# A change to a kernel

A Trainium2 kernel in Tile. Each change is traced through the code before it is run; then its result is given, and at the end why.

## The inputs

From the reference program:

~~~python
D_MODEL = 1024
BATCH = 1
SEQ = 2048
DEPTH = 1
HEAD_DIM = 64
MIX_WIDTH = D_MODEL
FOX_HEADS = (MIX_WIDTH // 2) // HEAD_DIM
SWA_Q_HEADS = (MIX_WIDTH // 2) // HEAD_DIM
SWA_KV_HEADS = 2
SWA_GROUP = SWA_Q_HEADS // SWA_KV_HEADS
WINDOW = 128
Q_BLOCK = 128
ROPE_THETA = 10000.0
RMS_EPS = 1e-6
FOX_W = FOX_HEADS * HEAD_DIM
SWA_W = SWA_Q_HEADS * HEAD_DIM
SWA_KV_W = SWA_KV_HEADS * HEAD_DIM
IN_SIZES = (FOX_W, FOX_W, FOX_W, FOX_HEADS, FOX_W, SWA_W, SWA_KV_W, SWA_KV_W, SWA_W)
IN_WIDTH = FOX_W * 4 + FOX_HEADS + SWA_W * 2 + SWA_KV_W * 2
kernel_name = "hybrid_fox_swa_sink_parallel_heads"
_drawn_inputs = setup_inputs
def setup_inputs(seed: int = 0) -> dict:
    key = jax.random.key(seed)
    ks = jax.random.split(key, 12)
    x = jax.random.normal(ks[0], (BATCH, SEQ, D_MODEL), jnp.float32)
    c = jax.random.normal(ks[1], (BATCH, D_MODEL), jnp.float32)
    positions = jnp.broadcast_to(jnp.arange(SEQ, dtype=jnp.int32)[None, :], (BATCH, SEQ))
    w_ada = jax.random.normal(ks[2], (DEPTH, D_MODEL, 3 * D_MODEL), jnp.float32) * (0.5 * D_MODEL ** -0.5)
    b_ada = jax.random.normal(ks[3], (DEPTH, 3 * D_MODEL), jnp.float32) * 0.02
    g_pre = 1.0 + 0.1 * jax.random.normal(ks[4], (DEPTH, D_MODEL), jnp.float32)
    w_in = jax.random.normal(ks[5], (DEPTH, D_MODEL, IN_WIDTH), jnp.float32) * D_MODEL ** -0.5
    b_fgate = jax.random.uniform(ks[6], (DEPTH, FOX_HEADS), jnp.float32, 1.0, 4.0)
    sinks = jax.random.normal(ks[7], (DEPTH, SWA_Q_HEADS), jnp.float32)
    w_out = jax.random.normal(ks[8], (DEPTH, MIX_WIDTH, D_MODEL), jnp.float32) * MIX_WIDTH ** -0.5
    g_post = 1.0 + 0.1 * jax.random.normal(ks[9], (DEPTH, D_MODEL), jnp.float32)
    return {"x": x, "c": c, "positions": positions, "w_ada": w_ada, "b_ada": b_ada,
            "g_pre": g_pre, "w_in": w_in, "b_fgate": b_fgate, "sinks": sinks,
            "w_out": w_out, "g_post": g_post}
def setup_inputs(seed=0):
    import zlib
    import numpy as np
    out = dict(_drawn_inputs(seed))
    spreads = {}
    factors = {'sinks': 8.0}
    for name, (base, spread) in spreads.items():
        noise = np.random.default_rng([zlib.crc32(name.encode()), seed]).standard_normal(out[name].shape)
        drawn = base * np.exp(spread * noise) if base else spread * noise
        out[name] = __import__('jax').numpy.asarray(drawn.astype(out[name].dtype))
    for name, factor in factors.items():
        out[name] = (out[name] * factor).astype(out[name].dtype)
    return out
~~~

## The kernel

This version passes the check below. Parts that the changes do not touch are left out, as marked.

~~~python
import math
from contextlib import ExitStack
import concourse.bass as bass
import concourse.tile as tile
from concourse import mybir
from concourse.bass_isa import ReduceOp
from concourse.masks import make_identity
from concourse._compat import with_exitstack
F32 = mybir.dt.float32
F32R = mybir.dt.float32r
F16 = mybir.dt.float16
BF16 = mybir.dt.bfloat16
I32 = mybir.dt.int32
AF = mybir.ActivationFunctionType
ALU = mybir.AluOpType
AX = mybir.AxisListType
P = 128
S = 2048
D = 1024
KT = D // P
NB = S // P
CH = 512
NCH = S // CH
HALF = 1024
EPS = 1e-6
PS_SCALE = 2.0 ** -25
NEG = -1.0e30
VB = P + 8
LIFT = 10.0 * math.log(2.0)
LIFT_A = 3.0 * math.log(2.0)
XA, XB, XC = 2.0 ** 15, 2.0 ** 6, 2.0 ** -5
XM, XR, VW = 66, 69, 129
TWO_PI = 2.0 * math.pi
OFF_QA, OFF_KA, OFF_VA, OFF_FA, OFF_ZA = 0, 512, 1024, 1536, 1544
OFF_QB, OFF_KB, OFF_VB, OFF_ZB = 2056, 2568, 2696, 2824
# ... lines 36 to 52 left out
):
    nc = tc.nc
    V, A, G, PE, SP = nc.vector, nc.scalar, nc.gpsimd, nc.tensor, nc.sync
    xs, os_ = x[0], out[0]
    w_ada0, w_in0, w_out0 = w_ada[0], w_in[0], w_out[0]
    DRAM = bass.MemoryType.DRAM
    PSUM = bass.MemoryType.PSUM
    dram = ctx.enter_context(tc.tile_pool(name="dram", bufs=1, space=DRAM))
    bkx = ExitStack()
    ps_bk = bkx.enter_context(tc.tile_pool(name="ps_bk", bufs=1, space=PSUM, reuse_waits="tile"))
    psx = ExitStack()
    ps_x = psx.enter_context(tc.tile_pool(name="ps_x", bufs=5, space=PSUM, reuse_waits="tile"))
    const = ctx.enter_context(tc.tile_pool(name="const", bufs=1))
    small = ctx.enter_context(tc.tile_pool(name="small", bufs=4))
    o_d = [dram.tile([CH, D], F32, name=f"o_d{t}") for t in range(NCH)]
    z_d = dram.tile([KT, P, S], F32, name="z_d")
    cs_d = dram.tile([32, S], F32, name="cs_d")
    sn_d = dram.tile([2, 32, S], F32, name="sn_d")
    mx_d = [dram.tile([P, 1], F32, name=f"mx_d{n}") for n in range(3)]
    gg_d = dram.tile([P, D], F32, name="gg_d")
    def sm(n, tag):
        return small.tile([P, n], F32, tag=tag, name=tag)
    def pow2_floor(dst, src, bits_tag):
        t = sm(1, bits_tag)
        V.tensor_scalar(t[:], src, 1.0e-30, None, op0=ALU.max)
        V.tensor_scalar(dst.bitcast(I32), t[:].bitcast(I32), 0x7F800000, None, op0=ALU.bitwise_and)
    def rsqrt_mean(dst, ss, n):
        v = sm(n, "rs_v")
        V.tensor_scalar(v[:], ss, 1.0 / D, EPS, op0=ALU.mult, op1=ALU.add)
        y = sm(n, "rs_y")
        h = small.tile([P, n], I32, tag="rs_h", name="rs_h")
        V.tensor_scalar(h[:], v[:].bitcast(I32), 1, None, op0=ALU.logical_shift_right)
        V.tensor_scalar(y[:].bitcast(I32), h[:], -1, 0x5F3759DF, op0=ALU.mult, op1=ALU.add)
        for it in range(3):
            t = sm(n, "rs_t")
            V.tensor_tensor(t[:], y[:], y[:], op=ALU.mult)
            V.tensor_tensor(t[:], t[:], v[:], op=ALU.mult)
            V.tensor_scalar(t[:], t[:], -0.5, 1.5, op0=ALU.mult, op1=ALU.add)
            y2 = dst if it == 2 else sm(n, "rs_y")
            V.tensor_tensor(y2[:], y[:], t[:], op=ALU.mult)
            y = y2
    right = ExitStack()
    hpool = right.enter_context(tc.tile_pool(name="hpool", bufs=1, side="right"))
    wpool = right.enter_context(tc.tile_pool(name="wpool", bufs=2, side="right"))
    wpq = right.enter_context(tc.tile_pool(name="wpq", bufs=1, side="right"))
    mxp = right.enter_context(tc.tile_pool(name="mxp", bufs=3, side="right"))
    early = ExitStack()
    def early_pool(name, bufs):
        return early.enter_context(tc.tile_pool(name=name, bufs=bufs, side="right", reuse_waits="tile"))
    xin, hst, vbw = early_pool("xin", 5), early_pool("hst", 3), early_pool("vbw", 1)
    swx = ExitStack()
    swc = swx.enter_context(tc.tile_pool(name="swc", bufs=1))
    hT = [hpool.tile([P, 2, KT, CH], F16, name=f"hT{i}") for i in range(NCH)]
    cosT = swc.tile([P, S], F32, name="cosT")
    sinT = swc.tile([P, S], F32, name="sinT")
    pH = const.tile([P, 1], F32, name="pH")
    Gp = const.tile([P, KT], F32, name="Gp")
    Shp = const.tile([P, KT], F32, name="Shp")
    ident = const.tile([P, P], F32, name="ident")
    identb = const.tile([P, P], BF16, name="identb")
    identh = const.tile([P, P], F16, name="identh")
    dmaskT = const.tile([P, P], BF16, name="dmaskT")
    lift = const.tile([P, 1], F32, name="lift")
    pfl = const.tile([P, 1], F32, name="pfl")
    csum = const.tile([P, 8, NB], F32, name="csum")
    dmask = const.tile([P, P], BF16, name="dmask")
    triu = const.tile([P, P], F32, name="triu")
    ones = const.tile([P, P], F32, name="ones")
    sil = const.tile([P, KT], F32, name="sil")
    kf = const.tile([P, 1], F32, name="kf")
    bmask = const.tile([P, 2 * P], F32, name="bmask")
    bfg = const.tile([P, 8], F32, name="bfg")
    snk = const.tile([P, 8], F32, name="snk")
    def kappa(pw, name):
        kap = const.tile([P, 1], F32, name=f"kap_{name}")
        V.tensor_scalar(kap[:], pw[:], pH[:], 0.125, op0=ALU.mult, op1=ALU.mult)
        return kap
    bk = [ps_bk.tile([P, CH], F32, name=f"bk{n}") for n in range(3)]
    held, order_ = set(), [0, 1, 2]
    def bank(hold=False):
        n = next(n for n in order_ if n not in held)
        order_.remove(n)
        order_.append(n)
        if hold:
            held.add(n)
        return n
    def release(n):
        held.discard(n)
        order_.remove(n)
        order_.append(n)
    late = []
    def after(n, f):
        late.append([n, f])
    def tick():
        now = [f for n, f in late if n <= 1]
        late[:] = [[n - 1, f] for n, f in late if n > 1]
        for f in now:
            f()
    wq = {}
    kaps_seen = []
    def w_load(key, pieces):
        width = VB if key == "vb" else P
        raw = (vbw if key == "vb" else wpool).tile([P, KT, width], F32, tag="wraw", name=f"wr_{key}")
        o = 0
        for col0, n in pieces:
            G.dma_start(raw[:, :, o:o + n], w_in0[:, col0:col0 + n].rearrange("(k p) n -> p k n", p=P))
            o += n
        wq[key] = [raw]
    def w_max(key):
        mx = sm(1, "w_mx")
        V.tensor_reduce(mx[:], wq[key][0][:], axis=AX.XY, op=ALU.max, apply_absolute_value=True)
        md = mx_d[len(kaps_seen) % 3]
        kaps_seen.append(key)
        G.dma_start(md[:], mx[:])
        wq[key].append(md)
    def w_back(key):
        mxr = mxp.tile([P, P], F32, tag="mxr", name="mxr")
        G.dma_start(mxr[:], wq[key].pop().rearrange("p o -> (p o)").partition_broadcast(P))
        wq[key].append(mxr)
    def w_split(key, floor):
        raw, mxr = wq[key]
# ... lines 174 to 184 left out
        whl = pool.tile([P, 2, KT, width], F16, tag="whl", name=f"wh_{key}")
# ... lines 186 to 189 left out
    scl, isc, czs, facs, kaps = {}, {}, {}, {}, {}
    def col(name):
        return const.tile([P, 1], F32, name=name)
# ... lines 193 to 214 left out
    def pieces(key):
        kind, j = key[:2], int(key[2:] or 0)
        if kind == "vb":
            return [(OFF_VB, P), (OFF_FA, 8)]
        if kind == "qk":
            return [(OFF_QA + j * 64, 64), (OFF_KA + j * 64, 64)]
        return [({"qb": OFF_QB, "kb": OFF_KB, "va": OFF_VA, "za": OFF_ZA, "zb": OFF_ZB}[kind] + j * P, P)]
    def proj_units(key, ci, evac):
        st_ = {}
        def unit(k):
            if k == 0:
                st_[0] = bank(True)
            whl, ps = wq[key], bk[st_[0]][:]
            for n, (a, b) in enumerate(((0, 0), (0, 1), (1, 0))):
                PE.matmul(ps, whl[:, a, k, :], hT[ci][:, b, k, :],
                          start=(k == 0 and n == 0), stop=(k == KT - 1 and n == 2))
            if k == KT - 1:
                evac(ps, lambda: release(st_[0]))
        return [lambda k=k: unit(k) for k in range(KT)]
    def value_units(key, ci, dst):
        st_ = {}
        def unit(n_):
            if n_ == 0:
                st_[0] = bank(True)
# ... lines 239 to 248 left out
                def low():
                    for h in range(2):
                        V.scalar_tensor_tensor(lo[:, :, h], pv4[:, :, h], PS_SCALE, hi[:, :, h],
                                               op0=ALU.mult, op1=ALU.subtract)
                    release(st_[0])
                after(2, low)
        return [lambda n=n: unit(n) for n in range(8)]
    def evac_z(kt, key, ci):
        def evac(ps, free):
            t = op_.tile([P, CH], F32, tag="tz", name="tz")
            def mul():
                V.scalar_tensor_tensor(t[:], t[:], 1.0, ps, op0=ALU.add, op1=ALU.mult)
                free()
                G.dma_start(z_d[kt, :, ci * CH:(ci + 1) * CH], t[:])
            after(1, lambda: A.activation(t[:], ps, AF.Tanh, scale=czs[key][:]))
            after(2, mul)
        return evac
    xt, rstd = {}, {}
    def load_x(t):
        xt[t] = xin.tile([P, D], F32, tag="xt", name=f"xt{t}")
        SP.dma_start(xt[t][:], xs[t * P:(t + 1) * P, :])
    def squares(ci):
        rstd[ci] = sm(4, "ss"), sm(4, "rst")
        for u in range(4):
            junk = hst.tile([P, D], BF16, tag="junk", name="junk", bufs=1)
            A.activation(junk[:], xt[ci * 4 + u][:], AF.Square, accum_out=rstd[ci][0][:, u:u + 1])
    def normal(ci):
        ss, rst = rstd.pop(ci)
        rsqrt_mean(rst, ss[:], 4)
        for u in range(4):
            t = ci * 4 + u
            V.tensor_scalar(xt[t][:], xt[t][:], rst[:, u:u + 1], None, op0=ALU.mult)
    def turn_x(ci, k):
        px = ps_x.tile([P, CH], F32, tag="x", name="px")
        for u in range(4):
            PE.transpose(px[:, u * P:(u + 1) * P], xt[ci * 4 + u][:, k * P:(k + 1) * P], ident[:])
        hf = hst.tile([P, CH], F32, tag="hf", name="hf")
        def split():
            V.tensor_copy(hT[ci][:, 0, k, :], hf[:])
            V.tensor_tensor(hT[ci][:, 1, k, :], hf[:], hT[ci][:, 0, k, :], op=ALU.subtract)
        after(1, lambda: A.activation(hf[:], px[:], AF.Identity, scale=Gp[:, k:k + 1], bias=Shp[:, k:k + 1]))
        after(2, split)
    start = ExitStack()
    st = start.enter_context(tc.tile_pool(name="start", bufs=1, reuse_waits="tile"))
    wad = start.enter_context(tc.tile_pool(name="wad", bufs=8, reuse_waits="tile"))
    with tc.manual_schedule():
        rows = st.tile([P, P], F32, name="rows")
        posi = st.tile([P, CH], I32, name="posi")
        ifr = st.tile([P, 1], F32, name="ifr")
# ... lines 298 to 304 left out
        def load_ada(half, k):
            wa[half, k] = wad.tile([P, D], F32, tag="wa", name=f"wa{half}{k}")
            SP.dma_start(wa[half, k][:], w_ada0[k * P:(k + 1) * P, half * D:(half + 1) * D])
# ... lines 308 to 322 left out
        cols = st.tile([P, 40], F32, name="cols")
        V.tensor_copy(cols[:], bk[0][:, :40])
        th = st.tile([P, KT], F32, name="th")
        A.activation(th[:], cols[:, 0:8], AF.Tanh, scale=0.5)
        hc = st.tile([P, KT], F32, name="hc")
# ... lines 328 to 338 left out
        zero = st.tile([P, 2 * P], F32, name="zero")
        V.memset(zero[:], 0.0)
        bm1 = st.tile([P, 2 * P], F32, name="bm1")
        G.affine_select(bm1[:], zero[:], [[-1, 2 * P]], ALU.is_ge, NEG, base=P, channel_multiplier=1)
        G.affine_select(bmask[:], bm1[:], [[1, 2 * P]], ALU.is_ge, NEG, base=-1, channel_multiplier=-1)
        dm32 = st.tile([P, P], F32, name="dm32")
        G.affine_select(dm32[:], zero[:, :P], [[-1, P]], ALU.is_ge, NEG, base=0, channel_multiplier=1)
        dm32t = st.tile([P, P], F32, name="dm32t")
        G.affine_select(dm32t[:], zero[:, :P], [[1, P]], ALU.is_ge, NEG, base=0, channel_multiplier=-1)
        G.affine_select(triu[:], ones[:], [[1, P]], ALU.is_ge, 0.0, base=0, channel_multiplier=-1)
        ang = st.tile([P, CH], F32, name="ang")
        kh = st.tile([P, CH], F32, name="kh")
        kl = st.tile([P, CH], F32, name="kl")
        V.tensor_copy(ang[:], posi[:])
        V.tensor_scalar(ang[:], ang[:], ifr[:], None, op0=ALU.mult)
        MAGIC = 1.5 * 2.0 ** 23
# ... lines 355 to 360 left out
        for _ in range(3):
# ... lines 362 to 369 left out
        PI_IN = 3.1415925
        V.tensor_scalar(ang[:], ang[:], PI_IN, -PI_IN, op0=ALU.min, op1=ALU.max)
        sp_ = st.tile([P, CH], F32, name="sp_")
        sn_ = st.tile([P, CH], F32, name="sn_")
        cs_ = st.tile([P, CH], F32, name="cs_")
# ... lines 375 to 389 left out
        acc = st.tile([P, D], F32, name="acc")
# ... lines 391 to 404 left out
        def col8(name):
            return st.tile([P, KT], F32, name=name)
# ... lines 407 to 418 left out
        bmx = st.tile([P, 1], F32, name="bmx")
        V.tensor_reduce(bmx[:], bnd[:], axis=AX.X, op=ALU.max)
        PE.transpose(bk[0][0:1, 0:P], bmx[:], ident[:])
        bm = st.tile([1, 1], F32, name="bm")
# ... lines 423 to 425 left out
        ipH = st.tile([P, 1], F32, name="ipH")
# ... lines 427 to 444 left out
    def open_fox():
        early.close()
        fxv = right.enter_context(tc.tile_pool(name="fxv", bufs=1, side="right", reuse_waits="tile"))
        vt = fx["vt"] = fxv.tile([P, NB, 8, VW], F16, name="vt")
        lk = fx["lk"] = fxv.tile([P, NB, XR], F16, name="lk")
        fx["lq"] = [fxv.tile([P, 4, XR], F16, name=f"lq{n}") for n in range(2)]
# ... lines 451 to 457 left out
    def va_units(j, ci):
        rows_ = slice(4 * ci, 4 * ci + 4)
        heads = slice(2 * j, 2 * j + 2)
        return value_units(f"va{j}", ci, lambda: (fx["vt"][:, rows_, heads, 0:64], fx["vt"][:, rows_, heads, 65:VW]))
    swa = ExitStack()
    def swa_pool(name, bufs, **kw):
        return swa.enter_context(tc.tile_pool(name=name, bufs=bufs, reuse_waits="tile", **kw))
    op_ = swa_pool("op", 3)
    onp = swa_pool("onp", 4)
    stp = swa_pool("stp", 2)
# ... lines 468 to 473 left out
    fl = fap.tile([P, NB, 8], F32, name="fl")
    kst = [kvp.tile([P, 2, S], F16, name=f"kst{g}") for g in range(2)]
    vb = kvp.tile([P, NB, 2, P], F16, name="vb")
    def evac_rope(ci, finish, pool):
        cols_ = slice(ci * CH, (ci + 1) * CH)
        def evac(ps, free):
            qf = swt.tile([P, CH], F32, tag="qf", name="qf")
            qs = swt.tile([P, CH], F32, tag="qs", name="qs")
            qc = op_.tile([P, CH], F32, tag="tz", name="qc")
            stg = pool.tile([P, 2, CH], F16, tag="st", name="stb")
            def copy():
                A.activation(qf[:], ps, AF.Copy, scale=PS_SCALE)
                for r in range(4):
                    SP.dma_start(qs[32 * r:32 * r + 32, :], qf[32 * (r ^ 1):32 * (r ^ 1) + 32, :])
            def cos():
                V.scalar_tensor_tensor(qc[:], ps, PS_SCALE, cosT[:, cols_], op0=ALU.mult, op1=ALU.mult)
                free()
            def low():
                V.tensor_tensor(stg[:, 1, :], qc[:], stg[:, 0, :], op=ALU.subtract)
                finish(stg)
            after(1, copy)
            after(2, cos)
            after(5, lambda: G.tensor_tensor(qs[:], qs[:], sinT[:, cols_], op=ALU.mult))
            after(6, lambda: V.tensor_tensor(qc[:], qc[:], qs[:], op=ALU.add))
            after(7, lambda: A.activation(stg[:, 0, :], qc[:], AF.Copy))
            after(8, low)
        return evac
    def kb_units(ci):
        cols_ = slice(ci * CH, (ci + 1) * CH)
        def finish(stg):
            for g in range(2):
                for h in range(2):
                    SP.dma_start(kst[g][64 * h:64 * h + 64, :, cols_], stg[64 * g:64 * g + 64, :, :])
        return proj_units("kb", ci, evac_rope(ci, finish, stp))
    def vb_units(ci):
        st_ = {}
        def unit(n_):
            u = n_ // 2
            if n_ % 4 == 0:
# ... lines 513 to 522 left out
                def high():
                    for h in range(2):
                        A.activation(vb[:, t0:t0 + 2, h, 0:64], ps2[:, :, 64 * h:64 * h + 64], AF.Copy, scale=PS_SCALE)
                def low():
                    for h in range(2):
                        V.scalar_tensor_tensor(vb[:, t0:t0 + 2, h, 64:128], ps2[:, :, 64 * h:64 * h + 64], PS_SCALE,
                                               vb[:, t0:t0 + 2, h, 0:64], op0=ALU.mult, op1=ALU.subtract)
                    V.scalar_tensor_tensor(fl[:, t0:t0 + 2, :], ps2[:, :, P:VB], kf[:],
                                           bfg[:].unsqueeze(1).broadcast_to([P, 2, 8]), op0=ALU.mult, op1=ALU.add)
                    release(n)
# ... lines 533 to 535 left out
    def gates():
        nf = fap.tile([P, NB, 8], F32, name="nf")
        V.tensor_scalar(nf[:], fl[:], -1.0, None, op0=ALU.mult)
        na = fap.tile([P, NB, 8], F32, name="na")
        V.tensor_tensor(na[:], fl[:], nf[:], op=ALU.min)
        def logs():
            A.activation(na[:], na[:], AF.Exp)
            A.activation(na[:], na[:], AF.Ln, bias=1.0)
        def sums():
# ... lines 545 to 549 left out
            cm = fap.tile([P, 2, NB, 8], F32, name="cm")
            V.tensor_copy(cm[:].rearrange("p a t h -> p (a t h)"), pc[:, 0:2 * P])
            tot = fap.tile([P, 8], F32, name="tot")
            V.memset(tot[:], 0.0)
            def add4(t0):
                for t in range(t0, t0 + 4):
                    V.tensor_tensor(csum[:, :, t], cm[:, 0, t, :], tot[:], op=ALU.add)
                    V.tensor_tensor(tot[:], tot[:], cm[:, 1, t, :], op=ALU.add)
# ... lines 558 to 562 left out
    def qb_units(j, ci):
        def finish(stg):
            ab[j, ci] = stg
        return proj_units(f"qb{j}", ci, evac_rope(ci, finish, abp))
    class Window:
        def __init__(self, j, i):
            self.j, self.i, self.g = j, i, j // 2
            self.k0 = max(i - 1, 0)
            self.w = (i + 1 - self.k0) * P
            self.nk = self.w // P
        def scores(self):
            w, i = self.w, self.i
            self.pss = ps_s.tile([P, 2, CH], F32, tag="s", name="pss")
            q, qo = ab[self.j, i // 4], (i % 4) * P
            for n, (a, b) in enumerate(((0, 0), (0, 1), (1, 0))):
                for h in range(2):
                    r = slice(64 * h, 64 * h + 64)
                    PE.matmul(self.pss[:, h, :w], q[r, a, qo:qo + P],
                              kst[self.g][r, b, self.k0 * P:(i + 1) * P], start=(n == 0), stop=(n == 2))
        def maxima(self):
            w, moff = self.w, 2 * P - self.w
            key = f"qb{self.j}"
            snk2 = snk[:, 2 * self.j:2 * self.j + 2]
            self.sm_ = sws.tile([P, 2, 2 * P + 1], F32, tag="ss", name="sm_")
            G.tensor_copy(self.sm_[:, :, w:w + 1], snk2.unsqueeze(2))
            m = sm(2, "b_m")
            for h in range(2):
                V.tensor_tensor_reduce(self.sm_[:, h, :w], self.pss[:, h, :w], bmask[:, moff:], scale=scl[key][:],
                                       scalar=snk2[:, h:h + 1], op0=ALU.add, op1=ALU.max, accum_out=m[:, h:h + 1])
            self.nb = sm(2, "b_nb")
            V.tensor_scalar(self.nb[:], m[:], -1.0, LIFT, op0=ALU.mult, op1=ALU.add)
        def exps(self):
            w, nb_ = self.w, self.nb
            self.rs = sm(2, "b_rs")
            for h in range(2):
                A.activation(self.sm_[:, h, :w + 1], self.sm_[:, h, :w + 1], AF.Exp, bias=nb_[:, h:h + 1],
                             accum_out=self.rs[:, h:h + 1])
        def turn(self):
            nk = self.nk
            px = ps_t.tile([P, 4, P], F32, tag="t", name="pxb")
            for h in range(2):
                for b in range(nk):
                    PE.transpose(px[:, h * nk + b, :], self.sm_[:, h, b * P:(b + 1) * P], ident[:])
            self.ptt = ptp.tile([P, 8, P], F16, tag="pt", name="ptb")
            hi, lo = self.ptt[:, 0:2 * nk, :], self.ptt[:, 2 * nk:4 * nk, :]
            def low():
                V.tensor_tensor(lo, px[:, 0:2 * nk, :], hi, op=ALU.subtract)
                self.rinv = sm(2, "b_ri")
                V.reciprocal(self.rinv[:], self.rs[:])
            after(2, lambda: A.activation(hi, px[:, 0:2 * nk, :], AF.Copy))
            after(3, low)
        def pv(self):
            nk, j, i = self.nk, self.j, self.i
            po = ps_pv.tile([P, 2, 64], F32, tag="pv", name="pob")
            for h in range(2):
                for b in range(nk):
                    for n, (pp_, vv) in enumerate(((0, 0), (0, 1), (1, 0))):
                        PE.matmul(po[:, h, :], self.ptt[:, (pp_ * 2 + h) * nk + b, :],
                                  vb[:, self.k0 + b, self.g, 64 * vv:64 * vv + 64],
                                  start=(b == 0 and n == 0), stop=(b == nk - 1 and n == 2))
            def out_():
                on = onp.tile([P, P], F32, tag="on", name="on")
                V.tensor_tensor(on[:].rearrange("p (h d) -> p h d", h=2), po[:],
                                self.rinv[:].unsqueeze(2).broadcast_to([P, 2, 64]), op=ALU.mult)
                G.dma_start(o_d[i // 4][(i % 4) * P:(i % 4 + 1) * P, (4 + j) * P:(5 + j) * P], on[:])
            after(1, out_)
    pkeys, punits = [], []
    def add(key, us):
        if key not in pkeys and key not in ("kb", "vb"):
            at = len(punits) - (24 if key[:2] == "za" else 0)
            for n, (lead, f) in enumerate(((42, lambda: w_load(key, pieces(key))), (30, lambda: w_max(key)),
                                           (20, lambda: w_back(key)), (8, lambda: w_done(key)))):
                if key != "zb0" or lead == 8:
                    events.setdefault(max(at - lead, n), []).append(f)
        if key not in pkeys:
            pkeys.append(key)
        punits.extend(us)
    events = {}
# ... lines 641 to 645 left out
    def at_slice(n, f):
        events.setdefault(n, []).append(f)
# ... lines 648 to 669 left out
    N_PRO = len(punits)
# ... lines 671 to 678 left out
    N_SWA = len(punits)
    for ci in range(2):
        add("va3", va_units(3, ci))
    def evac_qk(hd, ci):
        cols_ = slice(ci * CH, (ci + 1) * CH)
        def evac(ps, free):
            T = Ts[hd % 2]
            stg = stp.tile([P, 2, CH], F16, tag="st", name="stq")
            def lo():
                V.scalar_tensor_tensor(stg[:, 1, :], ps, PS_SCALE, stg[:, 0, :], op0=ALU.mult, op1=ALU.subtract)
                free()
                for n in range(2):
                    SP.dma_start(T[0:64, n, cols_], stg[0:64, 0, :])
                SP.dma_start(T[64:128, 3, cols_], stg[64:128, 0, :])
                SP.dma_start(T[0:64, 2:4, cols_], stg[64:128, :, :])
                SP.dma_start(T[64:128, 1, cols_], stg[0:64, 1, :])
            after(1, lambda: A.activation(stg[:, 0, :], ps, AF.Copy, scale=PS_SCALE))
            after(2, lo)
        return evac
    def qk_units(hd, ci):
        return proj_units(f"qk{hd}", ci, evac_qk(hd, ci))
    def za_units(hd, n):
        j, ci = hd // 2, 2 * (hd % 2) + n
        return proj_units(f"za{j}", ci, evac_z(j, f"za{j}", ci))
# ... lines 703 to 708 left out
    for hd in range(1, 9):
# ... lines 710 to 715 left out
    pos = [0]
    def fill(n, each=None):
        for _ in range(n):
            for f in events.pop(pos[0], []):
                f()
            punits[pos[0]]()
            pos[0] += 1
            if each:
                each()
    cnt = [0]
    def tick2():
        cnt[0] += 1
        if cnt[0] % 2 == 0:
            tick()
    swa_order = tc.manual_schedule()
    with swa_order:
        fill(N_PRO, tick2)
        for _ in range(4):
            tick()
        psx.close()
        ps_s = swa_pool("ps_s", 1, space=PSUM)
# ... lines 737 to 739 left out
        NW = len(windows)
# ... lines 741 to 759 left out
        tick()
        fill(5)
        windows[NW - 2].pv()
        tick()
        fill(5)
        tick()
        fill(6)
        windows[NW - 1].pv()
        tick()
        tick()
    swa.close()
    swx.close()
    fox = ExitStack()
    def fox_pool(name, bufs, **kw):
        return fox.enter_context(tc.tile_pool(name=name, bufs=bufs, reuse_waits="tile", **kw))
    ps_st = fox_pool("ps_st", 2, space=PSUM)
    ps_po = fox_pool("ps_po", 1, space=PSUM)
    op_ = fox_pool("opa", 2)
    stp = fox_pool("stpa", 3)
    fxq = fox_pool("fxq", 1, side="right")
    fxp = fox_pool("fxp", 2, side="right")
    fxh = fox_pool("fxh", 4, side="right")
    gat = fox_pool("gat", 1, side="right")
    gacc = gat.tile([P, D], F32, name="gacc")
    gw = {}
    def gate_load(k):
        gw[k] = gat.tile([P, D], F32, tag="gw", name=f"gw{k}")
        src = {KT: b_ada[0, 2 * D:3 * D].partition_broadcast(P), KT + 1: g_post[0].partition_broadcast(P)}
        G.dma_start(gw[k][:], src[k] if k in src else w_ada0[k * P:(k + 1) * P, 2 * D:3 * D])
    def gate_use(k):
        if k == 0:
            V.tensor_scalar(gacc[:], gw[k][:], sil[:, 0:1], None, op0=ALU.mult)
        elif k < KT:
            V.scalar_tensor_tensor(gacc[:], gw[k][:], sil[:, k:k + 1], gacc[:], op0=ALU.mult, op1=ALU.add)
        elif k == KT:
            for n in range(2):
                cc = slice(n * CH, (n + 1) * CH)
                pg = bk[bank()][:]
                PE.matmul(pg, ones[:], gacc[:, cc], start=True, stop=True)
                V.tensor_tensor(gw[k][:, cc], pg, gw[k][:, cc], op=ALU.add)
            V.tensor_copy(gacc[:], gw[k][:])
        else:
            V.tensor_tensor(gacc[:], gacc[:], gw[k][:], op=ALU.mult)
            G.dma_start(gg_d[:], gacc[:])
    def ext_rows(src, dst):
        px = bk[bank()][:]
        for u in range(4):
            PE.matmul(px[0:XR, u * P:(u + 1) * P], src[:, u, :], identh[:], start=True, stop=True)
        after(1, lambda: A.activation(dst, px[64:XR, :], AF.Copy))
    vt, lk, lq = fx["vt"], fx["lk"], fx["lq"]
    Ts = [fxq.tile([P, 4, S], F16, name=f"T{n}") for n in range(2)]
    def key_limbs(hd):
        cv = sm(NB, "a_cv")
        V.tensor_scalar(cv[:], csum[:, hd, :], isc[f"qk{hd}"][:], None, op0=ALU.mult)
        for col, x_, nx in ((64, XA, True), (65, XB, True), (68, XC, False)):
            V.tensor_scalar(lk[:, :, col], cv[:], 1.0 / x_, None, op0=ALU.mult)
            if nx:
                cv2 = sm(NB, "a_cv")
                V.scalar_tensor_tensor(cv2[:], lk[:, :, col], -x_, cv[:], op0=ALU.mult, op1=ALU.add)
                cv = cv2
    def key_rows(hd, c_):
        ext_rows(lk[:, 4 * c_:4 * c_ + 4, :], Ts[hd % 2][64:XR, 2, c_ * CH:(c_ + 1) * CH])
    mxt = {}
    def max_units(hd, ci):
        T = Ts[hd % 2]
        def seg(u, pc):
            if (u, pc) == (0, 0):
                mxt[hd, ci] = sm(16, "a_m")
            m3 = mxt[hd, ci][:].rearrange("p (u c) -> p u c", u=4)
            i = 4 * ci + u
            w = CH if pc < ci else (u + 1) * P
            mx = bk[bank()][:]
            PE.matmul(mx[:, :w], T[0:XM, 0, i * P:(i + 1) * P], T[0:XM, 2, pc * CH:pc * CH + w],
                      start=True, stop=pc < ci)
            if pc == ci:
                PE.matmul(mx[:, w - P:w], identb[:], dmask[:], start=False, stop=True)
            V.tensor_reduce(m3[:, u, pc:pc + 1], mx[:, :w], axis=AX.X, op=ALU.max)
# ... lines 837 to 849 left out
        def ext():
            ext_rows(lq[ci % 2], T[64:XR, 0, ci * CH:(ci + 1) * CH])
# ... lines 852 to 854 left out
    class Step:
        def __init__(self, hd, ci, blocks, first, last):
            self.hd, self.ci, self.first, self.last = hd, ci, first, last
            self.blocks, o = [], 0
            for b in blocks:
                u0 = max(0, b - 4 * ci)
                self.blocks.append((b, u0, o))
                o += CH - u0 * P
            self.w = o
        def scores(self):
            T, ci = Ts[self.hd % 2], self.ci
            self.st = ps_st.tile([P, 2 * CH], F32, tag="st", name="sta")
            for b, u0, o in self.blocks:
                w = CH - u0 * P
                kb_ = slice(b * P, (b + 1) * P)
                qc = slice(ci * CH + u0 * P, (ci + 1) * CH)
                diag = b >= 4 * ci
                PE.matmul(self.st[:, o:o + w], T[:, 3, kb_], T[:, 1, qc], start=True, stop=False)
                PE.matmul(self.st[:, o:o + w], T[0:XR, 2, kb_], T[0:XR, 0, qc], start=False, stop=not diag)
                if diag:
                    PE.matmul(self.st[:, o:o + P], identb[:], dmaskT[:], start=False, stop=True)
        def exp32(self):
            self.p32 = fxp.tile([P, 2 * CH], F32, tag="p32", name="p32")
            A.activation(self.p32[:, :self.w], self.st[:, :self.w], AF.Exp, scale=scl[f"qk{self.hd}"][:], bias=lift[:])
        def exp16(self):
            self.ph = fxh.tile([P, 2, 2 * CH], F16, tag="ph", name="pha")
            A.activation(self.ph[:, 0, :self.w], self.st[:, :self.w], AF.Exp, scale=scl[f"qk{self.hd}"][:], bias=lift[:])
        def low(self):
            V.tensor_tensor(self.ph[:, 1, :self.w], self.p32[:, :self.w], self.ph[:, 0, :self.w], op=ALU.subtract)
        def pv(self):
            hd, ph = self.hd, self.ph
            if self.first:
                self.po_[0] = ps_po.tile([P, 4, 65], F32, tag="po", name="poa")
            po = self.po_[0]
            for n, (b, u0, o) in enumerate(self.blocks):
                for u in range(u0, 4):
                    pq = slice(o + (u - u0) * P, o + (u - u0 + 1) * P)
                    PE.matmul(po[:, u, :], ph[:, 0, pq], vt[:, b, hd, 0:65],
                              start=(self.first and n == 0 and u == 0), stop=False)
                    PE.matmul(po[:, u, 0:64], ph[:, 0, pq], vt[:, b, hd, 65:VW], start=False, stop=False)
                    PE.matmul(po[:, u, :], ph[:, 1, pq], vt[:, b, hd, 0:65], start=False,
                              stop=(self.last and n == len(self.blocks) - 1))
            if self.last:
                rinv = sm(4, "a_ri")
                V.reciprocal(rinv[:], po[:, :, 64])
                on = op_.tile([P, 4, 64], F32, tag="ona", name="ona")
                V.tensor_tensor(on[:], po[:, :, 0:64], rinv[:].unsqueeze(2).broadcast_to([P, 4, 64]), op=ALU.mult)
                SP.dma_start(o_d[self.ci][:, hd * 64:(hd + 1) * 64].rearrange("(u p) d -> p u d", p=P), on[:])
        po_ = {}
    steps = []
    for hd in range(8):
        for ci in range(NCH):
            bl = [[b, b + 1] for b in range(0, 4 * ci + 4, 2)]
            steps += [Step(hd, ci, b, n == 0, n == len(bl) - 1) for n, b in enumerate(bl)]
    NS = len(steps) // 8
    munits, ext = [], None
    for hd in range(8):
        for ci in range(NCH):
            us, ext2 = max_units(hd, ci)
            munits += us[:2] + ([ext] if ext else []) + us[2:]
            ext = ext2
    munits.append(ext)
    M_HEAD, M_LEAD, PV_LAG = 44, 26, 2
    with tc.manual_schedule():
        mi = 0
        for n in range(2):
            for c_ in range(NCH):
                ext_rows(lq[0], Ts[n][64:XR, 0, c_ * CH:(c_ + 1) * CH])
                tick()
        fill(8, tick2)
        key_limbs(0)
        for c_ in range(NCH):
            key_rows(0, c_)
            tick()
        while pos[0] < N_V3 or mi < M_LEAD:
            if pos[0] < N_V3:
                fill(1)
            if mi < M_LEAD and pos[0] >= N_QK0 - 10:
                munits[mi]()
                mi += 1
            tick2()
        for _ in range(3):
            tick()
        steps[0].scores()
        p0, p_tot = pos[0], len(punits) - pos[0]
        w_all = sum(s.w for s in steps)
        w_acc = 0
        for s, stp_ in enumerate(steps):
            hd, r = divmod(s, NS)
            w_acc += stp_.w
            npn = p0 + min(p_tot, 48 * 8 * w_acc // w_all) - pos[0]
            m_goal = min(len(munits), M_LEAD + int(round((s + 1) * M_HEAD / NS)))
            todo = []
            nmn = m_goal - mi
            a = b = 0
            while a < npn or b < nmn:
                if b >= nmn or (a < npn and a * nmn <= b * npn):
                    todo.append(lambda: fill(1))
                    a += 1
                else:
                    todo.append(munits[mi + b])
                    b += 1
            mi = m_goal
            half = (len(todo) + 1) // 2
            if r == 2 and hd + 1 < 8:
                key_limbs(hd + 1)
            if s + 1 < len(steps):
                steps[s + 1].scores()
            stp_.exp32()
            tick()
            if s:
                steps[s - 1].low()
            for u in todo[:half]:
                u()
            stp_.exp16()
            tick()
            if s >= PV_LAG:
                steps[s - PV_LAG].pv()
            for u in todo[half:]:
                u()
            if 3 <= r < 7 and hd + 1 < 8:
                key_rows(hd + 1, r - 3)
            if s % 8 == 0 and s // 8 < KT + 2:
                gate_load(s // 8)
            if s % 8 == 6 and s // 8 < KT + 2:
                gate_use(s // 8)
        assert pos[0] == len(punits) and mi == len(munits) and not events
        tick()
        tick()
        steps[-1].low()
        for n in range(PV_LAG, 0, -1):
            steps[-n].pv()
    fox.close()
    bkx.close()
    right.close()
    ps_mm = ctx.enter_context(tc.tile_pool(name="ps_y", bufs=2, space=PSUM, reuse_waits="tile"))
    ps_s = ctx.enter_context(tc.tile_pool(name="ps_o", bufs=2, space=PSUM, reuse_waits="tile"))
    def out_pool(name, bufs, side):
        return ctx.enter_context(tc.tile_pool(name=name, bufs=bufs, side=side, reuse_waits="tile"))
    wo = out_pool("wo", 1, "right")
    wor = out_pool("wor", 2, "right")
    oin = out_pool("oin", 2, "left")
    yp = out_pool("yp", 2, "left")
    wohl = wo.tile([P, 2, KT, D], F32R, name="wohl")
    for k in range(KT):
        raw = wor.tile([P, D], F32, tag="raw", name="woraw")
        SP.dma_start(raw[:], w_out0[k * P:(k + 1) * P, :])
        fac = facs[f"za{k}" if k < 4 else f"zb{k - 4}"]
        A.activation(wohl[:, 0, k, :], raw[:], AF.Copy, scale=fac[:])
        V.scalar_tensor_tensor(wohl[:, 1, k, :], raw[:], fac[:], wohl[:, 0, k, :].bitcast(F32),
                               op0=ALU.mult, op1=ALU.subtract)
    gg = wo.tile([P, D], F32, name="gg2")
    SP.dma_start(gg[:], gg_d[:])
    for t in range(NB):
        rows_ = slice(t * P, (t + 1) * P)
        onat = oin.tile([P, D], F32, tag="onat", name="onat")
        SP.dma_start(onat[:], o_d[t // 4][(t % 4) * P:(t % 4 + 1) * P, :])
        zc = oin.tile([P, KT, P], F32, tag="zc", name="zc")
        SP.dma_start(zc[:], z_d[:, :, rows_].rearrange("k p n -> p k n"))
        pot = ps_s.tile([P, KT, P], F32, tag="s", name="pot")
        for k in range(KT):
            PE.transpose(pot[:, k, :], onat[:, k * P:(k + 1) * P], ident[:])
        V.tensor_tensor(zc[:], pot[:], zc[:], op=ALU.mult)
        ohl = oin.tile([P, 2, KT, P], F32R, tag="ohl", name="ohl")
        A.activation(ohl[:, 0], zc[:], AF.Copy)
        V.tensor_tensor(ohl[:, 1], zc[:], ohl[:, 0].bitcast(F32), op=ALU.subtract)
        xr = yp.tile([P, D], F32, tag="xr", name="xr")
        SP.dma_start(xr[:], xs[rows_, :])
        yg = yp.tile([P, D], F32, tag="yg", name="yg")
        ss = sm(2, "y_ss")
        for n in range(2):
            py = ps_mm.tile([P, CH], F32, tag="mm", name="py")
            cc = slice(n * CH, (n + 1) * CH)
            for k in range(KT):
                for m_, (a, b) in enumerate(((0, 0), (0, 1), (1, 0))):
                    PE.matmul(py[:], ohl[:, a, k, :], wohl[:, b, k, cc],
                              start=(k == 0 and m_ == 0), stop=(k == KT - 1 and m_ == 2))
            junk = yp.tile([P, CH], BF16, tag="yj", name="yj")
            A.activation(junk[:], py[:], AF.Square, accum_out=ss[:, n:n + 1])
            V.tensor_tensor(yg[:, cc], py[:], gg[:, cc], op=ALU.mult)
        V.tensor_tensor(ss[:, 0:1], ss[:, 0:1], ss[:, 1:2], op=ALU.add)
        rst = sm(1, "y_rs")
        rsqrt_mean(rst, ss[:, 0:1], 1)
        V.scalar_tensor_tensor(yg[:], yg[:], rst[:], xr[:], op0=ALU.mult, op1=ALU.add)
        SP.dma_start(os_[rows_, :], yg[:])
_INS = ["x", "c", "positions", "w_ada", "b_ada", "g_pre", "w_in", "b_fgate", "sinks", "w_out", "g_post"]
_OUTS = [((1, S, D), "float32")]
def kernel(**inputs):
    import numpy as _np
    import concourse.bacc as _bacc
    import concourse.tile as _tile
    from concourse import mybir as _mybir
    from concourse.bass_utils import run_bass_kernel_spmd as _run
    nc = _bacc.Bacc("TRN2", target_bir_lowering=False, num_devices=1)
    arrays, args = {}, []
    for name in _INS:
        a = _np.ascontiguousarray(inputs[name])
        arrays[f"in_{name}_dram"] = a
        args.append(nc.dram_tensor(f"in_{name}_dram", a.shape, _mybir.dt.from_np(a.dtype), kind="ExternalInput").ap())
    freq = _np.array([[10000.0 ** (-(j % 32) / 32.0)] for j in range(P)], _np.float32)
    arrays["in_freq_dram"] = freq
    args.append(nc.dram_tensor("in_freq_dram", freq.shape, _mybir.dt.from_np(freq.dtype), kind="ExternalInput").ap())
    for i, (shape, dtype) in enumerate(_OUTS):
        dt = _mybir.dt.from_np(_np.dtype(dtype))
        args.append(nc.dram_tensor(f"out_{i}_dram", shape, dt, kind="ExternalOutput").ap())
    with _tile.TileContext(nc) as tc:
        hybrid_layer(tc, *args)
    r = _run(nc, [arrays], core_ids=[0])
    return r.results[0]["out_0_dram"]
~~~

## The check

Each version is built for the chip and then run in the instruction-level simulator with its race detector on. The run must end, and the outputs must be finite and agree with the reference within bounds. A version can fail by a data race, a semaphore race, a deadlock, NaN or inf, wrong values, a read of memory that it has not written, or a refusal by the build. The simulator fills memory that was never written with NaN and refuses most reads of bytes that still belong to an earlier tile. Tile gives a tile its slot at its first write; tiles of one tag take their slots in the order in which the code first writes them, while other ready work may be reordered; a deadlock over slots is found when the kernel is built.

## Change 1, to the kernel above

~~~diff
--- before.py
+++ after.py
@@ -69,7 +69,6 @@
     cs_d = dram.tile([32, S], F32, name="cs_d")
     sn_d = dram.tile([2, 32, S], F32, name="sn_d")
     mx_d = [dram.tile([P, 1], F32, name=f"mx_d{n}") for n in range(3)]
-    gg_d = dram.tile([P, D], F32, name="gg_d")
     def sm(n, tag):
         return small.tile([P, n], F32, tag=tag, name=tag)
     def pow2_floor(dst, src, bits_tag):
@@ -777,9 +776,10 @@
     op_ = fox_pool("opa", 2)
     stp = fox_pool("stpa", 3)
     fxq = fox_pool("fxq", 1, side="right")
-    fxp = fox_pool("fxp", 2, side="right")
-    fxh = fox_pool("fxh", 4, side="right")
     gat = fox_pool("gat", 1, side="right")
+    fxs = ExitStack()
+    fxp = fxs.enter_context(tc.tile_pool(name="fxp", bufs=2, side="right", reuse_waits="tile"))
+    fxh = fxs.enter_context(tc.tile_pool(name="fxh", bufs=4, side="right", reuse_waits="tile"))
     gacc = gat.tile([P, D], F32, name="gacc")
     gw = {}
     def gate_load(k):
@@ -800,7 +800,6 @@
             V.tensor_copy(gacc[:], gw[k][:])
         else:
             V.tensor_tensor(gacc[:], gacc[:], gw[k][:], op=ALU.mult)
-            G.dma_start(gg_d[:], gacc[:])
     def ext_rows(src, dst):
         px = bk[bank()][:]
         for u in range(4):
@@ -915,6 +914,91 @@
             ext = ext2
     munits.append(ext)
     M_HEAD, M_LEAD, PV_LAG = 44, 26, 2
+    def w_slot(n):
+        i, r = divmod(n, 4)
+        a, m = divmod(r, 2)
+        return hT[i][:, a, 4 * m:4 * m + 4, :].rearrange("p k n -> p (k n)").bitcast(F32R)
+    w_raw = {}
+    def w_out_load(k):
+        w_raw[k] = (wpq if k % 2 else gat).tile([P, D], F32, tag="whl" if k % 2 else "gw", name=f"wo{k}")
+        SP.dma_start(w_raw[k][:], w_out0[k * P:(k + 1) * P, :])
+    def w_out_split(k):
+        fac = facs[f"za{k}" if k < 4 else f"zb{k - 4}"]
+        raw = w_raw.pop(k)
+        A.activation(w_slot(k), raw[:], AF.Copy, scale=fac[:])
+        V.scalar_tensor_tensor(w_slot(8 + k), raw[:], fac[:], w_slot(k).bitcast(F32), op0=ALU.mult, op1=ALU.subtract)
+    oio = {}
+    class Out:
+        def __init__(self, t):
+            self.t = t
+        def load(self):
+            t = self.t
+            rows_ = slice(t * P, (t + 1) * P)
+            self.o = wpool.tile([P, D], F32, tag="wraw", name="onat")
+            SP.dma_start(self.o[:], o_d[t // 4][(t % 4) * P:(t % 4 + 1) * P, :])
+            self.z = wpool.tile([P, KT, P], F32, tag="whl", name="zc")
+            SP.dma_start(self.z[:], z_d[:, :, rows_].rearrange("k p n -> p k n"))
+            self.x = oio["x"]()
+            SP.dma_start(self.x[:], xs[rows_, :])
+        def turn(self, h):
+            px = bk[bank()][:].rearrange("p (k n) -> p k n", k=4)
+            ks = slice(4 * h, 4 * h + 4)
+            for k in range(4):
+                PE.transpose(px[:, k, :], self.o[:, (4 * h + k) * P:(4 * h + k + 1) * P], ident[:])
+            v = Ts[0][:, 2 * (self.t % 2):2 * (self.t % 2) + 2, :].bitcast(F32R).rearrange("p a (k n) -> p a k n", k=KT)
+            self.hl = v
+            after(1, lambda: V.tensor_tensor(self.z[:, ks, :], px, self.z[:, ks, :], op=ALU.mult))
+            after(2, lambda: A.activation(v[:, 0, ks, :], self.z[:, ks, :], AF.Copy))
+            after(3, lambda: V.tensor_tensor(v[:, 1, ks, :], self.z[:, ks, :], v[:, 0, ks, :].bitcast(F32),
+                                             op=ALU.subtract))
+        def product(self, n, k):
+            cc = slice(n * CH, (n + 1) * CH)
+            if k == 0:
+                self.b = bank(True)
+                if n == 0:
+                    self.y = oio["y"]()
+                    self.ss = sm(2, "y_ss")
+            py, b = bk[self.b][:], self.b
+            for m_, (i, j) in enumerate(((0, 0), (0, 1), (1, 0))):
+                PE.matmul(py, self.hl[:, i, k, :], w_slot(8 * j + k)[:, cc],
+                          start=(k == 0 and m_ == 0), stop=(k == KT - 1 and m_ == 2))
+            if k < KT - 1:
+                return
+            def evac():
+                junk = stp.tile([P, 2, CH], BF16, tag="st", name="yj")
+                A.activation(junk[:, 0, :], py, AF.Square, accum_out=self.ss[:, n:n + 1])
+                V.tensor_tensor(self.y[:, cc], py, gacc[:, cc], op=ALU.mult)
+                release(b)
+            after(1, evac)
+            if n == 1:
+                after(3, self.store)
+        def store(self):
+            ss, y = self.ss, self.y
+            V.tensor_tensor(ss[:, 0:1], ss[:, 0:1], ss[:, 1:2], op=ALU.add)
+            rst = sm(1, "y_rs")
+            rsqrt_mean(rst, ss[:, 0:1], 1)
+            V.scalar_tensor_tensor(y[:], y[:], rst[:], self.x[:], op0=ALU.mult, op1=ALU.add)
+            SP.dma_start(os_[self.t * P:(self.t + 1) * P, :], y[:])
+    outs = [Out(t) for t in range(NB)]
+    ounits = [lambda: outs[0].turn(0), lambda: outs[0].turn(1)]
+    for t in range(NB):
+        for q in range(16):
+            ounits.append(lambda t=t, q=q: outs[t].product(q // 8, q % 8))
+            if t + 1 < NB and q in (4, 7):
+                ounits.append(lambda t=t, q=q: outs[t + 1].turn(int(q == 7)))
+    opos = [0]
+    N_IN = 2 + 2 * 18
+    oio["x"] = lambda: wpq.tile([P, D], F32, tag="whl", name="xr")
+    oio["y"] = lambda: gat.tile([P, D], F32, tag="gw", name="yg")
+    def ofill(n, each=None):
+        for _ in range(n):
+            n_, q = divmod(opos[0] - 2, 18)
+            if opos[0] >= 2 and q == 0 and 2 <= n_ + 2 < NB:
+                outs[n_ + 2].load()
+            ounits[opos[0]]()
+            opos[0] += 1
+            if each:
+                each()
     with tc.manual_schedule():
         mi = 0
         for n in range(2):
@@ -937,19 +1021,22 @@
             tick()
         steps[0].scores()
         p0, p_tot = pos[0], len(punits) - pos[0]
-        w_all = sum(s.w for s in steps)
+        w_all = sum(s.w for s in steps[:7 * NS])
         w_acc = 0
         for s, stp_ in enumerate(steps):
             hd, r = divmod(s, NS)
             w_acc += stp_.w
-            npn = p0 + min(p_tot, 48 * 8 * w_acc // w_all) - pos[0]
+            npn = p0 + min(p_tot, 8 + p_tot * w_acc // w_all) - pos[0]
+            fil = fill
+            if hd == 7 and r >= 7:
+                npn, fil = N_IN * (r - 6) // (NS - 7) - opos[0], ofill
             m_goal = min(len(munits), M_LEAD + int(round((s + 1) * M_HEAD / NS)))
             todo = []
             nmn = m_goal - mi
             a = b = 0
             while a < npn or b < nmn:
                 if b >= nmn or (a < npn and a * nmn <= b * npn):
-                    todo.append(lambda: fill(1))
+                    todo.append(lambda: fil(1))
                     a += 1
                 else:
                     todo.append(munits[mi + b])
@@ -974,69 +1061,33 @@
                 u()
             if 3 <= r < 7 and hd + 1 < 8:
                 key_rows(hd + 1, r - 3)
+            if hd == 7 and r < 8:
+                w_out_load(r)
+            if hd == 7 and 1 <= r <= 8:
+                w_out_split(r - 1)
+            if hd == 7 and r in (5, 6):
+                outs[r - 5].load()
             if s % 8 == 0 and s // 8 < KT + 2:
                 gate_load(s // 8)
             if s % 8 == 6 and s // 8 < KT + 2:
                 gate_use(s // 8)
-        assert pos[0] == len(punits) and mi == len(munits) and not events
-        tick()
+        assert pos[0] == len(punits) and mi == len(munits) and opos[0] == N_IN and not events
         tick()
         steps[-1].low()
         for n in range(PV_LAG, 0, -1):
             steps[-n].pv()
+        tick()
+        tick()
+        fxs.close()
+        oiop = fox_pool("oio", 2, side="right")
+        oio["x"] = lambda: oiop.tile([P, D], F32, tag="xr", name="xr")
+        oio["y"] = lambda: oiop.tile([P, D], F32, tag="yg", name="yg")
+        ofill(len(ounits) - opos[0], tick2)
+        for _ in range(4):
+            tick()
     fox.close()
     bkx.close()
     right.close()
-    ps_mm = ctx.enter_context(tc.tile_pool(name="ps_y", bufs=2, space=PSUM, reuse_waits="tile"))
-    ps_s = ctx.enter_context(tc.tile_pool(name="ps_o", bufs=2, space=PSUM, reuse_waits="tile"))
-    def out_pool(name, bufs, side):
-        return ctx.enter_context(tc.tile_pool(name=name, bufs=bufs, side=side, reuse_waits="tile"))
-    wo = out_pool("wo", 1, "right")
-    wor = out_pool("wor", 2, "right")
-    oin = out_pool("oin", 2, "left")
-    yp = out_pool("yp", 2, "left")
-    wohl = wo.tile([P, 2, KT, D], F32R, name="wohl")
-    for k in range(KT):
-        raw = wor.tile([P, D], F32, tag="raw", name="woraw")
-        SP.dma_start(raw[:], w_out0[k * P:(k + 1) * P, :])
-        fac = facs[f"za{k}" if k < 4 else f"zb{k - 4}"]
-        A.activation(wohl[:, 0, k, :], raw[:], AF.Copy, scale=fac[:])
-        V.scalar_tensor_tensor(wohl[:, 1, k, :], raw[:], fac[:], wohl[:, 0, k, :].bitcast(F32),
-                               op0=ALU.mult, op1=ALU.subtract)
-    gg = wo.tile([P, D], F32, name="gg2")
-    SP.dma_start(gg[:], gg_d[:])
-    for t in range(NB):
-        rows_ = slice(t * P, (t + 1) * P)
-        onat = oin.tile([P, D], F32, tag="onat", name="onat")
-        SP.dma_start(onat[:], o_d[t // 4][(t % 4) * P:(t % 4 + 1) * P, :])
-        zc = oin.tile([P, KT, P], F32, tag="zc", name="zc")
-        SP.dma_start(zc[:], z_d[:, :, rows_].rearrange("k p n -> p k n"))
-        pot = ps_s.tile([P, KT, P], F32, tag="s", name="pot")
-        for k in range(KT):
-            PE.transpose(pot[:, k, :], onat[:, k * P:(k + 1) * P], ident[:])
-        V.tensor_tensor(zc[:], pot[:], zc[:], op=ALU.mult)
-        ohl = oin.tile([P, 2, KT, P], F32R, tag="ohl", name="ohl")
-        A.activation(ohl[:, 0], zc[:], AF.Copy)
-        V.tensor_tensor(ohl[:, 1], zc[:], ohl[:, 0].bitcast(F32), op=ALU.subtract)
-        xr = yp.tile([P, D], F32, tag="xr", name="xr")
-        SP.dma_start(xr[:], xs[rows_, :])
-        yg = yp.tile([P, D], F32, tag="yg", name="yg")
-        ss = sm(2, "y_ss")
-        for n in range(2):
-            py = ps_mm.tile([P, CH], F32, tag="mm", name="py")
-            cc = slice(n * CH, (n + 1) * CH)
-            for k in range(KT):
-                for m_, (a, b) in enumerate(((0, 0), (0, 1), (1, 0))):
-                    PE.matmul(py[:], ohl[:, a, k, :], wohl[:, b, k, cc],
-                              start=(k == 0 and m_ == 0), stop=(k == KT - 1 and m_ == 2))
-            junk = yp.tile([P, CH], BF16, tag="yj", name="yj")
-            A.activation(junk[:], py[:], AF.Square, accum_out=ss[:, n:n + 1])
-            V.tensor_tensor(yg[:, cc], py[:], gg[:, cc], op=ALU.mult)
-        V.tensor_tensor(ss[:, 0:1], ss[:, 0:1], ss[:, 1:2], op=ALU.add)
-        rst = sm(1, "y_rs")
-        rsqrt_mean(rst, ss[:, 0:1], 1)
-        V.scalar_tensor_tensor(yg[:], yg[:], rst[:], xr[:], op0=ALU.mult, op1=ALU.add)
-        SP.dma_start(os_[rows_, :], yg[:])
 _INS = ["x", "c", "positions", "w_ada", "b_ada", "g_pre", "w_in", "b_fgate", "sinks", "w_out", "g_post"]
 _OUTS = [((1, S, D), "float32")]
 def kernel(**inputs):
~~~

### Trace

1. Diff, hunk by hunk.
 - `gg_d` and its DMA go; `gacc` in pool `gat` must hold the gate product to the end.
 - `gat` is opened before `fxp` and `fxh`, which move to a closable stack `fxs`.
 - `w_slot`, `w_out_load`, `w_out_split`: `w_out` limbs go into `hT` as F32R. Raw rows use `wpq` tag `whl` (odd k) and `gat` tag `gw` (even k).
 - `Out`: `onat` in `wpool`/`wraw`, `zc` in `wpool`/`whl`, `xr` from `oio["x"]`, limbs in `Ts[0]`, products in the `bk` banks, `yg` from `oio["y"]`.
 - Pace: `w_all` covers seven heads; head 7 takes `ofill` from r = 7.
 - Head 7 gains loads at r < 8, splits at r = 1..8, and `outs[0]`, `outs[1]` loads at r = 5, 6.
 - Tail: `fxs.close()`, pool `oiop`, remaining units; the old output loop goes.

2. Constants. Blocks per `ci` are 2, 4, 6 and 8, so `NS` = 20 and there are 160 steps. `N_IN` = 38. Max units per head are 4+8+12+16 segments plus 4 `ext` = 44, so 352 in all, which agrees with `M_HEAD`.

3. `w_slot` shape: `hT[i][:, a, 4m:4m+4, :]` is 4×512 F16 = 4096 bytes = 1024 F32R. Slots 0..15 map to i = 0..3 and four quarters each, without overlap. Are the `hT` readers finished? At the end of head 6 `w_acc == w_all`, so `min(p_tot, 8 + p_tot)` = `p_tot` and all projection units are issued. The first split is at head 7, r = 1. This closes on the pacing line.

4. Gate: `gate_use(9)` runs at s = 78, in head 3, and finishes `gacc`. Nothing writes `gacc` later, so `gacc[:, cc]` in `evac` is sound. Tag `gw` is then free for `wo0`.

5. DRAM inputs of `outs[0]`. The last z evacuations fire within two ticks of head 7's start, before r = 5. `o_d[0]` for head 7 is stored by `steps[s - PV_LAG].pv()` at r = 3, since the last step of ci = 0 is r = 1. `outs[1]` at r = 6 and `outs[2]`, `outs[3]` read the same `o_d[0]`. Order holds there.

6. `Ts[0]`: head 7 uses `Ts[7 % 2]` = `Ts[1]`, so head 6's tile is free by r = 7. The view [P, 2, 2048] F16 becomes [P, 2, 1024] F32R, then [P, 2, 8, 128]. Two halves alternate by `t % 2`. The shape is legal.

7. Tag `whl` of `wpq`, which has `bufs=1`. List its first writes in head 7 in code order:
 - r = 1: `wo1`; r = 3: `wo3`; r = 5: `wo5` from `w_out_load(5)`.
 - r = 5, further down: `outs[0].load()` takes `self.x = oio["x"]()`, and `oio["x"]` is set before the loop to `wpq.tile([P, D], F32, tag="whl", name="xr")`. It needs `wo5` freed, by the split at r = 6.
 - r = 6: `outs[1].load()` takes another `xr` from the same tag.
 - r = 7: `w_out_load(7)` takes `wo7` from the same tag.
 Question: when does each `xr` become free?

8. Its one reader is `store`: `V.scalar_tensor_tensor(y[:], y[:], rst[:], self.x[:], ...)`. That comes after `product(1, 7)`, through `rst`, which needs `ss` from both product halves. `product(n, 7)` reads `w_slot(8 * j + 7)`, that is slots 7 and 15.

9. Who writes slots 7 and 15? Only `w_out_split(7)`, issued at r = 8, from `raw = w_raw.pop(7)`, which is `wo7`. In the code order product k = 7 of `outs[0]` comes at r = 10: units reach 38*4//13 = 11, and units 8..10 are q = 5, 6, 7. So it follows the split and truly depends on it.

10. The cycle: `xr` of `outs[1]` waits for the one slot, held by `xr` of `outs[0]`. That is freed by `outs[0].store`, which needs `product` k = 7, which needs `w_out_split(7)`, which needs `wo7`. `wo7` needs the same slot after both `xr` tiles, since tiles of a tag are first written in code order. Reordering other ready work cannot help, because each link is a data dependence or the tag order. Both `xr` DMAs and `wo7` also sit in that order on `SP`. Does a second slot exist? `wpq` is opened with `bufs=1`, and the later `oiop` replacement of `oio["x"]` comes only after the loop. No line opens the cycle.

11. A second place, limb timing. At r = 7 npn = 38//13 = 2 and nmn = 352 − 349 = 3, so `turn(0)` of `outs[0]` is first in `todo`, in the first half. Its `after(1)`, `after(2)`, `after(3)` fire at r = 7 tick 2, r = 8 tick 1 and r = 8 tick 2. At r = 8 npn = 76//13 − 2 = 3 and half = 2, so `product(0, 0)` and `product(0, 1)` are issued between the two r = 8 ticks. They read `hl[:, 1, 0..1, :]` before the subtraction that writes it is issued. Tile would order that as a write after a read, so the matmul would take head 6's old F16 bits. This is a value fault, met only if the kernel builds and runs.

12. Also at r = 8, `outs[2].load()` wants the `wpool` `whl` slot of `outs[0].z` while later-issued `A` and `V` instructions still read that tile. Those engines do not wait on `SP` for this, so the pending reads alone need not close a cycle; step 10 does not rest on it.

13. Banks at r = 7: `turn(0)`, then two max units, use three different banks before tick 2 reads `px`; `turn(1)` and one more unit follow before the next tick. No bank is retaken early. Accumulation products hold theirs by `bank(True)` until `release(b)`.

14. Weighing: the `wpq` cycle exists on every schedule and is met in slot allocation, before any value is computed. The early limb read of step 11 would give wrong or overflowing values, but ranks behind it. The left-out lines (`w_split`'s choice of pool among them) do not alter the `wpq` sequence in head 7. The forecast is a deadlock found by the build.

Verdict before the run: it deadlocks (chance of passing: 2 in 100).

### Result

The version deadlocked.

~~~text
DeadlockException: Deadlock detected!
Tile xr_15227 (needed by I-15228, InstDMACopy from kernel.py::942) is waiting for a slot of tag 'whl' of pool 'wpq' (bufs=1); all of that tag's slots are held by xr_15182.
If the tiles on a line above must be live at the same time, raise bufs= for their tag or give some of them another tag.
  line 1111, in kernel: with _tile.TileContext(nc) as tc:
~~~

## Trying a fix

Steps 7 to 10 found this: `xr_15182` is the tile of `outs[0]`, `xr_15227` that of `outs[1]`, on `wpq`'s single `whl` slot. Loading `xr` only at `product(1, 0)` puts it behind `wo7`. The limb read of step 11 and the early `outs[2].load()` of step 12 are paced away.

~~~diff
--- before.py
+++ after.py
@@ -939,6 +939,4 @@
             self.z = wpool.tile([P, KT, P], F32, tag="whl", name="zc")
             SP.dma_start(self.z[:], z_d[:, :, rows_].rearrange("k p n -> p k n"))
-            self.x = oio["x"]()
-            SP.dma_start(self.x[:], xs[rows_, :])
         def turn(self, h):
             px = bk[bank()][:].rearrange("p (k n) -> p k n", k=4)
@@ -959,4 +957,7 @@
                     self.y = oio["y"]()
                     self.ss = sm(2, "y_ss")
+                else:
+                    self.x = oio["x"]()
+                    SP.dma_start(self.x[:], xs[self.t * P:(self.t + 1) * P, :])
             py, b = bk[self.b][:], self.b
             for m_, (i, j) in enumerate(((0, 0), (0, 1), (1, 0))):
@@ -1030,5 +1031,5 @@
             fil = fill
             if hd == 7 and r >= 7:
-                npn, fil = N_IN * (r - 6) // (NS - 7) - opos[0], ofill
+                npn, fil = 2 + (N_IN - 2) * max(r - 8, 0) // (NS - 9) - opos[0], ofill
             m_goal = min(len(munits), M_LEAD + int(round((s + 1) * M_HEAD / NS)))
             todo = []
~~~

Tag `whl` now runs `wo1`, `wo3`, `wo5`, `wo7`, then `xr` at r = 12 and r = 17, with `outs[0].store` at r = 15 between them. Both turns finish at the first tick of r = 9, before any product or `outs[2].load()`. The count still ends at 2 + 36 = 38. What remains open is the faster projection pace, whose unit order is left out, and the F32R views over `hT` and `Ts[0]`. A pass is the likelier outcome. Chance of passing: 80 in 100.

The patched version was refused by the build.

~~~text
DOES NOT COMPILE: [INTERNAL_ERROR] [NCC_INLA001] Unhandled exception with message: === BIR verification failed ===
Reason: Instruction output is consumed by FP32r matmult I-15336 but is not rounded to FP32r
Instruction: I-477
Opcode: TensorCopy
Instruction Source: (TensorCopy: I-477)Source Kernel "kernel:"File "kernel.py",line 286
Output index: 0
Argument AP:
Access Pattern: [[8192,128],[1,512]]
Offset: 0
Memory Location: {hT0_103}@SB<0,163808>(128x16384)#Internal DebugInfo: <hT0_103||[128, 2, 8, 512]>
[cut]
~~~

### A second try, on top of the first

The deadlock is gone: the kernel got past slot allocation, and a fault it had hidden shows. `I-477`, the `TensorCopy` of line 286, likely that of `split`, writes F16 limbs into `hT0`, and FP32r matmul `I-15336` consumes that memory. It is one location `[128, 2, 8, 512]`, so the verifier counts the F16 copy as a producer, although `w_out_split` overwrites it. `w_slot` with `.bitcast(F32R)` set this off. `Ts[0]`, written as F16 by the `A.activation` of `ext_rows` and viewed as F32R in `turn`, has the same slip. The message is cut after the location. New F32R tiles for `w_out` would take 65536 bytes beside `hT`. A repair must drop the rounding demand on both reused tiles. Plain F32 operands, as in the gate product, do so with one product and no low limb.

~~~diff
--- before.py
+++ after.py
@@ -918,5 +918,5 @@
         i, r = divmod(n, 4)
         a, m = divmod(r, 2)
-        return hT[i][:, a, 4 * m:4 * m + 4, :].rearrange("p k n -> p (k n)").bitcast(F32R)
+        return hT[i][:, a, 4 * m:4 * m + 4, :].rearrange("p k n -> p (k n)").bitcast(F32)
     w_raw = {}
     def w_out_load(k):
@@ -927,5 +927,4 @@
         raw = w_raw.pop(k)
         A.activation(w_slot(k), raw[:], AF.Copy, scale=fac[:])
-        V.scalar_tensor_tensor(w_slot(8 + k), raw[:], fac[:], w_slot(k).bitcast(F32), op0=ALU.mult, op1=ALU.subtract)
     oio = {}
     class Out:
@@ -944,10 +943,8 @@
             for k in range(4):
                 PE.transpose(px[:, k, :], self.o[:, (4 * h + k) * P:(4 * h + k + 1) * P], ident[:])
-            v = Ts[0][:, 2 * (self.t % 2):2 * (self.t % 2) + 2, :].bitcast(F32R).rearrange("p a (k n) -> p a k n", k=KT)
+            v = Ts[0][:, 2 * (self.t % 2):2 * (self.t % 2) + 2, :].bitcast(F32).rearrange("p a (k n) -> p a k n", k=KT)
             self.hl = v
             after(1, lambda: V.tensor_tensor(self.z[:, ks, :], px, self.z[:, ks, :], op=ALU.mult))
             after(2, lambda: A.activation(v[:, 0, ks, :], self.z[:, ks, :], AF.Copy))
-            after(3, lambda: V.tensor_tensor(v[:, 1, ks, :], self.z[:, ks, :], v[:, 0, ks, :].bitcast(F32),
-                                             op=ALU.subtract))
         def product(self, n, k):
             cc = slice(n * CH, (n + 1) * CH)
@@ -961,7 +958,5 @@
                     SP.dma_start(self.x[:], xs[self.t * P:(self.t + 1) * P, :])
             py, b = bk[self.b][:], self.b
-            for m_, (i, j) in enumerate(((0, 0), (0, 1), (1, 0))):
-                PE.matmul(py, self.hl[:, i, k, :], w_slot(8 * j + k)[:, cc],
-                          start=(k == 0 and m_ == 0), stop=(k == KT - 1 and m_ == 2))
+            PE.matmul(py, self.hl[:, 0, k, :], w_slot(k)[:, cc], start=(k == 0), stop=(k == KT - 1))
             if k < KT - 1:
                 return
~~~

No FP32r operand remains in the kernel, so neither `hT` nor `Ts[0]` needs a rounded producer. The gate product already multiplies F32 by F32 over 512 columns. Eight matmuls a bank start once and stop once; the freed slots 8 to 15 and the upper limb rows have no reader. Tile counts and ticks stay as they were. Left open are the pacing over left-out unit order and verifier rules not yet reached. A pass is likely. Chance of passing: 82 in 100.

The patched version passed the check.

The run confirms that no FP32r rule bars the build and that the F32 results stay within bounds; the patched version was not run on a chip. It cures both faults but gives up the limb split, and the loading of `xr` in `load`. "No FP32r operand remains in the kernel" is read from the printed lines only; the left-out lines were not checked for it. The repacing was never tested alone. "A repair must drop the rounding demand" says too much: F32R tiles of their own, as `wohl` and `ohl` were before the change, meet that demand, though whether they fit beside the other tiles is open. "It is one location `[128, 2, 8, 512]`, so the verifier counts the F16 copy" also goes beyond the message: the copy named there covers the first 512 F16 elements of `hT0`, which lie inside `w_slot(0)`, so the message does not tell a rule about the whole location from one about overlapping bytes.

## Why change 1 failed

The rule that decides the deadlock is stated with the check: tiles of one tag are first written in code order, so a one-slot tag cannot serve a later tile that its present holder's last reader depends on. Before the change the raw rows and `xr` had separate tags, `raw` and `xr`, each with two slots, so neither waited for the other.

The second fault has its own rule, borne out by the build's message: the output of a computing instruction such as this `TensorCopy`, when an FP32r matmul consumes it, must be rounded to FP32r, and the verifier also counted an F16 write to bytes that `w_out_split` overwrites before the products read them. A bitcast changes the view, not the producer. Before the change `wohl` and `ohl` were F32R tiles of their own, written only as F32R. With F32 operands the demand is gone.

On a chip. The build stops while the instructions are being ordered, so no program exists and nothing reaches a chip.

The trace in hindsight. Steps 7 to 10 decided the first fault, and the message confirmed the holder and the waiter; it does not print the `wo7` link. Step 2 calls "blocks" what `bl` counts as pairs of blocks, and its `NS` = 20 stands. Step 2's count of 352 and steps 11 and 13 rest partly on the left-out lines of `max_units`.

Steps 3 and 6 checked sizes, shapes and readers of the F32R views, but not their producers. "The shape is legal" in step 6 was therefore too little to let the view pass: the build refused the like view of `hT`. Step 14 ranked the early limb read next behind the deadlock, while this refusal came first.

Step 11's early limb read recounts correctly, but no run tested it. The patched version starts the products at r = 9, after the first tick there, and drops the low limb. Step 12's doubt about `outs[2].load()` is not settled by the runs, because the same pacing moves that load behind the last use of `outs[0].z`.

To carry over. When a new tile joins a tag, list every first write of that tag in code order. Wherever a tile must wait for a slot, check that the last reader of the holder that must free it does not depend on a tile of the same tag, or a DMA on the same queue, that comes behind the waiting tile. When a tile is reused through a bitcast, check also who wrote its memory location before, and whether the new reader makes a demand on those writers.
